# A change to a kernel

A Trainium2 kernel in raw Bass. Each change is traced through the code before it is run; then its result is given, and at the end why.

## The inputs

From the reference program:

~~~python
D_MODEL = 1024
BATCH = 1
SEQ = 256
DEPTH = 1
N_MIXERS = 2
EPS = 1e-5
CONV_WIDTH = 31
CONF_INNER = D_MODEL
SSM_EXPAND = 2
D_INNER = SSM_EXPAND * D_MODEL
SSM_HEAD_DIM = 64
SSM_HEADS = D_INNER // SSM_HEAD_DIM
SSM_GROUPS = 8
SSM_STATE = 128
SSM_CONV = 4
SSD_CHUNK = 128
SSM_CONV_DIM = D_INNER + 2 * SSM_GROUPS * SSM_STATE
SSM_IN_WIDTH = 2 * D_INNER + 2 * SSM_GROUPS * SSM_STATE + SSM_HEADS
N_EXPERTS = 32
TOP_K = 4
D_FF = D_MODEL
SWIGLU_LIMIT = 7.0
SWIGLU_ALPHA = 1.702
MOE_BLOCK = 256
kernel_name = 'hybrid_conformer_mamba2_moe_adaln'
~~~

The reference program's inputs, by name, type and shape:

~~~text
x: float32 [1, 256, 1024]
c: float32 [1, 1024]
ada_w: float32 [1, 1024, 6144]
ada_b: float32 [1, 6144]
mix_norm_g: float32 [1, 1024]
ffn_norm_g: float32 [1, 1024]
conf_pw1_w: float32 [1, 1024, 2048]
conf_pw1_b: float32 [1, 2048]
conf_dw_w: float32 [1, 31, 1024]
conf_dw_b: float32 [1, 1024]
conf_ln_g: float32 [1, 1024]
conf_ln_b: float32 [1, 1024]
conf_pw2_w: float32 [1, 1024, 1024]
conf_pw2_b: float32 [1, 1024]
ssm_in_w: float32 [0, 1024, 6176]
ssm_conv_w: float32 [0, 4, 4096]
ssm_conv_b: float32 [0, 4096]
ssm_dt_bias: float32 [0, 32]
ssm_a_log: float32 [0, 32]
ssm_d: float32 [0, 32]
ssm_norm_g: float32 [0, 2048]
ssm_out_w: float32 [0, 2048, 1024]
router_w: float32 [1, 1024, 32]
router_b: float32 [1, 32]
exp_w1: float32 [1, 32, 1024, 2048]
exp_b1: float32 [1, 32, 2048]
exp_w2: float32 [1, 32, 1024, 1024]
exp_b2: float32 [1, 32, 1024]
final_norm_g: float32 [1024]
~~~

## The kernel

This version passes the check below. Parts that the changes do not touch are left out, as marked.

~~~python
from contextlib import ExitStack
import concourse.bass as bass
from concourse import mybir
F32 = mybir.dt.float32
BF16 = mybir.dt.bfloat16
I32 = mybir.dt.int32
U32 = mybir.dt.uint32
ALU = mybir.AluOpType
ACT = mybir.ActivationFunctionType
AX = mybir.AxisListType
P = 128
EPS = 1e-5
LIMIT = 7.0
ALPHA = 1.702
TOP_K = 4
NARROW = 64
WIDE = 128
RING = 12
UNROLL = 2
PE_TAPS, PE_TAPS_LAST = 3, 9
POOL_TAPS, POOL_TAPS_LAST = 12, 10
DIAGS = PE_TAPS + PE_TAPS_LAST
def build_trunk(nc, x, c, ada_w, ada_b, mix_g, ffn_g, pw1_w, pw1_b, dw_w, dw_b, ln_g, ln_b,
                pw2_w, pw2_b, router_w, router_b, exp_w1, exp_b1, exp_w2, exp_b2, final_g, out):
    T, D = x.shape[1], x.shape[2]
    E = router_w.shape[2]
    F = exp_w2.shape[2]
    TAPS = dw_w.shape[1]
    PAD = TAPS - 1
    KT = D // P
    TT = T // P
    H = F // 2
    EXTRA = 8
    NCH = 12
    GROUPS = 3
# ... lines 36 to 41 left out
    CH_EXP = len(stream)
    assert E == 32 and T == 2 * WIDE and D == 1024 and NCH == RING and CH_EXP % RING == 0
    ctx = ExitStack()
    with ctx:
        def sb(name, shape, dt=F32):
            return ctx.enter_context(nc.sbuf_tensor(name, shape, dt))
        def sem(name):
            return ctx.enter_context(nc.semaphore(name))
        def share(t):
            on_pe = PE_TAPS_LAST if t == KT - 1 else PE_TAPS
            return on_pe, on_pe + (POOL_TAPS_LAST if t == KT - 1 else POOL_TAPS)
        diags_to = [sum(share(u)[0] for u in range(t + 1)) for t in range(KT)]
        def pairs(t):
            return (share(t)[1] - share(t)[0]) // 2
# ... lines 56 to 86 left out
        def pair(n):
            return products[:, n % 2, :, :]
# ... lines 89 to 99 left out
        g2half = sb("g2half", [P, H])
        g2full = sb("g2full", [P, D])
        rw = sb("rw", [P, KT, E])
        rb = sb("rb", [E, 1])
        ident = sb("ident", [P, P])
        mean_of = sb("mean_of", [P, P])
        ones_bf = sb("ones_bf", [P, P], BF16)
        before = sb("before", [P, P], BF16)
# ... lines 108 to 142 left out
        bank = [ctx.enter_context(nc.psum_tensor(f"bank{n}", [P, 512], F32)) for n in range(8)]
        S_PS = [bank[6:8], bank[4:6]]
# ... lines 145 to 176 left out
        def w_slot(n):
            return ring[:, n % RING, :]
        def chunk_in(n):
            return landed[n % RING], 16 * (n // RING + 1)
        def widths(eng, it):
            return [eng.value_load(wide[0:1, bass.ds(it * UNROLL + j, 1)], min_val=0, max_val=1)
                    for j in range(UNROLL + 2)]
        def either(eng, is_wide, emit):
            with eng.If(is_wide > 0):
                emit(True)
            with eng.Else():
                emit(False)
        @block.sync
        def _(sp):
            def row(v, at, k):
                sp.dma_start(vrow[at:at + k, :], v.rearrange("(r b) -> r b", b=P)).then_inc(s_vec, 16)
# ... lines 193 to 205 left out
            for n, (what, k) in enumerate(stream):
# ... lines 207 to 222 left out
                if n == RING - 1:
                    sp.dma_start(g2full[:, :], ada_b[0, 5 * D:6 * D].partition_broadcast(P)).then_inc(s_g2b, 16)
                    for g in range(4):
                        sp.dma_start(b2f[g * E:(g + 1) * E, :],
# ... lines 227 to 229 left out
            def expert(i, e):
                for q in range(NCH):
                    sp.wait_ge(used, i * NCH + (CH_EXP + q - RING + 1))
                    if q < KT:
                        dst = w_slot(q)
                        src = w1_rows[bass.ds(e, 1), q, :, :].rearrange("e p n -> (e p) n")
                    else:
                        dst = w_slot(q).rearrange("p (a n) -> p a n", a=2)
                        src = w2_rows[bass.ds(e, 1), q - KT, :, :, :].rearrange("e p a n -> (e p) a n")
                    sp.dma_start(dst, src).then_inc(landed[q], 16)
# ... lines 240 to 253 left out
        def _(pool):
            n = [0]
            def step(ins):
                n[0] += 1
                ins.then_inc(pool_s, 1)
            added = [0]
            step(pool.memset(ident[:, :], 0.0))
            step(pool.memset(pick[:, :, :], 0.0))
            step(pool.memset(before[:, :], 1.0))
            pool.wait_ge(pool_s, 3)
            pool.affine_select(out=ident[:, :], in_=ident[:, :], compare_op=ALU.not_equal, fill=1.0,
                               base=0, pattern=[[-1, P]], channel_multiplier=1).then_inc(s_const, 1)
            for r in range(2):
# ... lines 267 to 270 left out
            pool.iota(iota_w[:, :, :], pattern=[[WIDE, 2], [1, WIDE]], base=0, channel_multiplier=0,
                      allow_small_or_imprecise_dtypes=True).then_inc(s_const, 1)
            pool.iota(iota_n[:, :, :], pattern=[[0, 2], [1, NARROW]], base=0, channel_multiplier=0,
                      allow_small_or_imprecise_dtypes=True).then_inc(s_const, 1)
            pool.iota(iota_e[:, :], pattern=[[1, E]], base=0, channel_multiplier=0,
                      allow_small_or_imprecise_dtypes=True).then_inc(s_const, 1)
            for t in range(KT):
                sums = poolsum[:, t % 2, :, :]
# ... lines 279 to 292 left out
        def _(a):
            n = [0]
            def step(ins):
                n[0] += 1
                ins.then_inc(act_s, 1)
                return n[0]
# ... lines 299 to 306 left out
            def squares(lo, hi, src):
                return a.activation(scratch[:, lo:hi, :], src[:, lo:hi, :], ACT.Square)
# ... lines 309 to 312 left out
            def sqrt(k, b):
                a.wait_ge(p_st, k)
                a.wait_ge(s_const_v, 1)
                a.activation(root, bank[b][:, 0:T], ACT.Sqrt, bias=eps[:, 0:1]).then_inc(s_root, 1)
            sqrt(1, 6)
            def modrow_out(g):
                a.wait_ge(used, number["ada", g * KT + KT - 1] + 1)
                if g:
                    a.wait_ge(p_row, g)
                a.activation(modrow, bank[7][:, :], ACT.Copy).then_inc(s_row, 1)
            modrow_out(0)
            def diagonals(t):
                if t >= 2:
                    a.wait_ge(p_taps, t - 1)
                for m in range(share(t)[0]):
                    s = (t % 2) * PE_TAPS + m
                    a.activation(diag[:, s, :], ident[:, :], ACT.Copy,
                                 scale=dwcol[:, t * TAPS + m:t * TAPS + m + 1]).then_inc(s_diag, 1)
            made = [0]
# ... lines 332 to 393 left out
            def high(b):
                t, d0 = b // 2, (b % 2) * 512
                a.wait_ge(p_h2, b + 1)
                a.activation(hsplit[:, 0, t, d0:d0 + 512], bank[1 + b][:, :], ACT.Copy).then_inc(s_hi, 1)
# ... lines 398 to 409 left out
            def xg_out(cnt, b, w):
                a.wait_ge(xg_done, cnt)
                if w:
                    a.activation(xg[:, b, 0:4, :], bank[4][:, :].rearrange("p (k s) -> p k s", k=4), ACT.Copy)
                    a.activation(xg[:, b, 4:8, :], bank[5][:, :].rearrange("p (k s) -> p k s", k=4),
                                 ACT.Copy).then_inc(xg_ready, 1)
                else:
                    a.activation(xg[:, b, :, 0:NARROW], bank[4][:, :].rearrange("p (k s) -> p k s", k=KT),
                                 ACT.Copy).then_inc(xg_ready, 1)
            def oT_out(cnt, b):
                a.wait_ge(oT_done, cnt)
                a.activation(onehotT[:, b, :, :], bank[6][:, 0:TT * P].rearrange("p (t s) -> p t s", t=TT),
                             ACT.Copy).then_inc(oT_ready, 1)
            def sigmoids(i2, w):
                c = H if w else H // 2
                for h in range(2):
                    a.wait_ge(g_clamped, i2 + (h + 1))
                    a.activation(act[:, h * c:(h + 1) * c], g_lim[h][:, 0:c], ACT.Sigmoid,
                                 scale=ALPHA).then_inc(sig_ready, 1)
            def actT_out(i2, w, h):
                q = 4 if w else 2
                a.wait_ge(aT_done, i2 + (h + 1))
                a.activation(actT[:, q * h:q * h + q, :],
                             bank[5 - h][:, 0:q * P].rearrange("p (q s) -> p q s", q=q), ACT.Copy).then_inc(aT_ready, 1)
            def item(it, j, ws):
                i, i2 = it * UNROLL, it * (2 * UNROLL) + 2 * j
                either(a, ws[j + 1], lambda w: sigmoids(i2, w))
                either(a, ws[j + 2], lambda w: xg_out(i + (j + 2), 1 - j, w))
                either(a, ws[j + 1], lambda w: actT_out(i2, w, 0))
                oT_out(i + (j + 2), 1 - j)
                either(a, ws[j + 1], lambda w: actT_out(i2, w, 1))
# ... lines 441 to 449 left out
            with a.If(more > 0):
                with a.Fori(0, more) as i:
                    with a.If(i > 0):
                        oT_out(i + (E + 1), 0)
                        xg_out(i + (E + 1), 0, True)
                    sigmoids(i * 2 + 2 * E, True)
                    for h in range(2):
                        actT_out(i * 2 + 2 * E, True, h)
            for t in range(TT):
                a.wait_ge(s_sum, 1)
# ... lines 460 to 465 left out
        def _(v):
            n = [0]
            def step(ins):
                n[0] += 1
                ins.then_inc(dve, 1)
                return n[0]
            def link(ins):
                v.wait_ge(dve, step(ins))
# ... lines 474 to 485 left out
            for b in range(3):
                step(v.tensor_copy(bsel[E * b:E * b + E, 0:E], ident[0:E, 0:E]))
            v.wait_ge(p_dw, 1)
            v.tensor_copy(dwcol[:, :], bank[1][:, 0:KT * TAPS]).then_inc(v_dw, 1)
# ... lines 490 to 495 left out
            def rstd_out(k):
                v.wait_ge(s_root, k)
                v.reciprocal(rstd, root).then_inc(s_rstd, 1)
                v.wait_ge(s_rstd, k)
            def over_tiles(ap, k):
                return ap.unsqueeze(1).to_broadcast([P, k, T])
# ... lines 502 to 505 left out
            def modulation(g):
                v.wait_ge(p_row, g + 1)
                turned = bank[0][:, :].rearrange("p (q j r) -> p j q r", q=4, j=4)[:, :, :, 0]
                v.tensor_tensor(modcol[:, g, :].rearrange("p (j q) -> p j q", j=4), turned,
                                vcol[:, AB + 16 * g:AB + 16 * g + 16].rearrange("p (j q) -> p j q", j=4),
                                ALU.add).then_inc(s_mod, 1)
                v.wait_ge(s_mod, g + 1)
# ... lines 513 to 530 left out
            def gated(t):
                v.wait_ge(s_glu, t + 1)
                v.scalar_tensor_tensor(out=upad[:, t, PAD:], in0=bank[1 + t % 2][:, 0:T],
                                       scalar=vcol[:, PB1 + t:PB1 + t + 1], in1=glu[:, t % 2, :],
                                       op0=ALU.add, op1=ALU.mult).then_inc(s_u, 1)
# ... lines 536 to 555 left out
            def others_taps(t):
                v.wait_ge(p_taps, t + 1)
                link(v.tensor_tensor(conv[:, t, :], conv[:, t, :], bank[3 + t % 2][:, 0:T], ALU.add))
                v.wait_ge(g_taps, t + 1)
                v.tensor_tensor(conv[:, t, :], conv[:, t, :], poolsum[:, t % 2, 0, :], ALU.add).then_inc(s_conv, 1)
# ... lines 561 to 582 left out
            for r in range(2):
                step(v.tensor_tensor(g2full[:, r * H:(r + 1) * H], bank[6 + r][:, :],
                                     g2full[:, r * H:(r + 1) * H], ALU.add))
            v.wait_ge(dve, n[0])
            for r in range(2):
                step(v.tensor_copy(g2half[64 * r:64 * r + 64, :], g2full[64 * r:64 * r + 64, r * H:(r + 1) * H]))
            for m in range(KT):
                v.wait_ge(s_y2, m + 1)
# ... lines 591 to 625 left out
            def rest_of(b):
                t, d0 = b // 2, (b % 2) * 512
                v.wait_ge(s_hi, b + 1)
                v.tensor_tensor(rest[b], bank[1 + b][:, :], hsplit[:, 0, t, d0:d0 + 512], ALU.subtract
                                ).then_inc(s_rest, 1)
            def low(b):
                t, d0 = b // 2, (b % 2) * 512
                v.wait_ge(s_mid, b + 1)
                v.tensor_tensor(hsplit[:, 2, t, d0:d0 + 512], rest[b], hsplit[:, 1, t, d0:d0 + 512],
                                ALU.subtract).then_inc(s_lov, 1)
# ... lines 636 to 650 left out
            def select(i, b, w, second=0):
                iota = iota_w[:, second, :] if w else iota_n[:, :, :].rearrange("p a s -> p (a s)")
                m = WIDE if w else NARROW
                for t in range(TT):
                    v.tensor_scalar(onehot[:, b, t, :], iota, slot[:, t, bass.ds(i, 1)], None,
                                    ALU.is_equal).then_inc(sel_ready, 1)
                    v.tensor_scalar(onehot_bf[:, b, t, 0:m], iota[:, 0:m], slot[:, t, bass.ds(i, 1)], None,
                                    ALU.is_equal).then_inc(sel_ready, 1)
                v.tensor_copy(bias_of[:, b, 0:m], bsel[:, bass.ds(i, 1)].to_broadcast([3 * E, m])
                              ).then_inc(sel_ready, 1)
# ... lines 661 to 680 left out
            def take_b2():
                v.wait_ge(p_b2, 1)
                v.wait_ge(s_x2c, 4)
                for t in range(TT):
                    for r in range(2):
                        ins = v.tensor_tensor(acc[:, t, r * H:(r + 1) * H], acc[:, t, r * H:(r + 1) * H],
                                              S_PS[t][r][:, :], ALU.add)
                ins.then_inc(acc_done, 1)
            def accumulate(i2, i, t):
                v.wait_ge(sc_done, i2 + t + 1)
                for r in range(2):
                    ins = v.scalar_tensor_tensor(out=acc[:, t, r * H:(r + 1) * H], in0=S_PS[t][r][:, :],
                                                 scalar=gate[:, t, bass.ds(i, 1)],
                                                 in1=acc[:, t, r * H:(r + 1) * H], op0=ALU.mult, op1=ALU.add)
                ins.then_inc(acc_done, 1)
            def activations(i2, w):
                c = H if w else H // 2
                ps = [[bank[2 * h + n][:, :] if w else bank[n][:, h * c:(h + 1) * c] for n in range(2)]
                      for h in range(2)]
                for h in range(2):
                    v.tensor_scalar(g_lim[h][:, 0:c], ps[h][0], LIMIT, None, ALU.min).then_inc(g_clamped, 1)
                if w:
                    for h in range(2):
                        v.tensor_scalar(u_lim[h][:, 0:c], ps[h][1], LIMIT, -LIMIT, ALU.min,
                                        ALU.max).then_inc(u_clamped, 1)
                for h in range(2):
                    if not w:
                        v.tensor_scalar(u_lim[h][:, 0:c], ps[h][1], LIMIT, -LIMIT, ALU.min,
                                        ALU.max).then_inc(u_clamped, 1)
                    v.wait_ge(u_clamped, i2 + (h + 1))
                    v.wait_ge(g_clamped, i2 + (h + 1))
                    v.scalar_tensor_tensor(out=u_lim[h][:, 0:c], in0=u_lim[h][:, 0:c], scalar=1.0,
                                           in1=g_lim[h][:, 0:c], op0=ALU.add, op1=ALU.mult).then_inc(mid_act, 1)
                    v.wait_ge(mid_act, i2 + (h + 1))
                    v.wait_ge(sig_ready, i2 + (h + 1))
                    v.tensor_tensor(act[:, h * c:(h + 1) * c], act[:, h * c:(h + 1) * c], u_lim[h][:, 0:c],
                                    ALU.mult).then_inc(act_ready, 1)
            def y_out(w):
                if w:
                    v.tensor_tensor(ysb[:, 0, :], bank[2][:, :], g2full[:, 0:H], ALU.mult)
                    v.tensor_tensor(ysb[:, 1, :], bank[3][:, :], g2full[:, H:], ALU.mult).then_inc(y_ready, 1)
                else:
                    v.tensor_tensor(ysb[:, 0, :], bank[2][:, :], g2half[:, :], ALU.mult).then_inc(y_ready, 1)
            def item(it, j, ws):
                i, i2 = it * UNROLL, it * (2 * UNROLL) + 2 * j
                ch = it * (UNROLL * NCH) + (CH_EXP + NCH * j)
                def select_next(w):
                    v.wait_ge(used, ch - 4)
                    select(i + (j + 1), 1 - j, w)
                either(v, ws[j + 2], select_next)
                for t in range(TT):
                    accumulate(i2, i + j, t)
                def middle(w):
                    v.wait_ge(used, ch + KT)
                    activations(i2, w)
                    v.wait_ge(used, ch + NCH)
                    y_out(w)
                either(v, ws[j + 1], middle)
            link(v.tensor_scalar(first[:, :], iota_e[:, :], -1.0, float(E), ALU.mult, ALU.add))
            link(v.tensor_tensor(first[:, :], first[:, :], over[:, :], ALU.mult))
            link(v.max(order[:, :], first[:, :]))
            v.tensor_scalar(eidx[:, :], order[0:1, :], -1.0, float(E), ALU.mult, ALU.add).then_inc(x_sp, 1)
            v.wait_ge(x_sp, 1)
            e0 = v.value_load(eidx[0:1, 0:1], min_val=0, max_val=E)
            step(v.tensor_scalar(slot[:, :, E:E + 1], slot[:, :, bass.ds(e0, 1)], float(-WIDE), None, ALU.add))
            step(v.tensor_copy(bsel[:, E:E + 1], bsel[:, bass.ds(e0, 1)]))
            take_b2()
            v.wait_ge(dve, n[0])
            v.wait_ge(acc_done, 1)
            with v.Fori(0, E // UNROLL) as it:
                ws = widths(v, it)
                for j in range(UNROLL):
                    item(it, j, ws)
            for t in range(TT):
                accumulate(2 * E, E, t)
            more = v.value_load(extras[0:1, 0:1], min_val=0, max_val=EXTRA)
            with v.If(more > 0):
                with v.Fori(0, more) as i:
                    e = v.value_load(eidx[0:1, bass.ds(i, 1)], min_val=0, max_val=E - 1)
                    with v.If(i > 0):
                        select(e, 0, True, second=1)
                    v.wait_ge(used, i * NCH + (CH_EXP + E * NCH + KT))
                    activations(i * 2 + 2 * E, True)
                    v.wait_ge(used, i * NCH + (CH_EXP + E * NCH + NCH))
                    y_out(True)
                    for t in range(TT):
                        accumulate(i * 2 + (2 * E + 2), e + 1, t)
                    v.wait_ge(acc_done, i * 2 + (2 * E + 5))
                    v.tensor_copy(most[:, :], eps[:, :]).then_inc(x_sel, 1)
                    v.wait_ge(x_sel, i + 1)
            with v.Else():
                v.wait_ge(acc_done, 2 * E + 3)
            v.tensor_copy(frstd[:, 0:1], eps[:, :]).then_inc(s_sum, 1)
            v.wait_ge(s_fng, 16)
            for t in range(TT):
                v.wait_ge(s_fr, t + 1)
                v.reciprocal(frstd[:, t:t + 1], fin[:, t:t + 1]).then_inc(s_ff, 1)
                v.wait_ge(s_ff, t + 1)
                v.scalar_tensor_tensor(out=acc[:, t, :], in0=acc[:, t, :], scalar=frstd[:, t:t + 1], in1=fng,
                                       op0=ALU.mult, op1=ALU.mult).then_inc(s_fin, 1)
        @block.tensor
        def _(pe):
            mm, tr = pe.matmul, pe.transpose
            pe.wait_ge(s_const, 7)
            pe.wait_ge(s_vec, 16 * 9)
            tr(bank[0][:, 0:120], vrow[0:120, :], ident[0:120, 0:120]).then_inc(p_vec, 1)
            pe.wait_ge(s_dw, 16)
            for k in range(KT):
                ins = tr(bank[1][:, k * TAPS:(k + 1) * TAPS], dwrow[:, k * P:(k + 1) * P], ident[0:TAPS, 0:TAPS])
            ins.then_inc(p_dw, 1)
            pe.wait_ge(s_x, 16)
            for k in range(KT):
                for t in range(TT):
                    ins = tr(bank[2 + k // 2][:, (k % 2) * T + t * P:(k % 2) * T + (t + 1) * P],
                             acc[:, t, k * P:(k + 1) * P], ident[:, :])
                if k % 2:
                    ins.then_inc(p_x, 1)
            def mean(b, src, k):
                return mm(bank[b][:, 0:T], mean_of[:, :], src[:, k, :], start=(k == 0), stop=(k == KT - 1))
            pe.wait_ge(s_const_v, 1)
            for k in range(KT):
                if k % 4 == 0:
                    pe.wait_ge(s_sq, k // 4 + 1)
                ins = mean(6, scratch, k)
            ins.then_inc(p_st, 1)
            def ada(kk):
                g, k = kk // KT, kk % KT
                n = number["ada", kk]
                pe.wait_ge(*chunk_in(n))
                if k == 0 and g:
                    pe.wait_ge(s_row, g)
                for j in range(4):
                    ins = mm(bank[7][32 * j:32 * j + 32, :], cwide[:, k, :], w_slot(n)[:, 512 * j:512 * j + 512],
                             start=(k == 0), stop=(k == KT - 1))
                ins.then_inc(used, 1)
            def turn_row(g):
                pe.wait_ge(s_row, g + 1)
                if g:
                    pe.wait_ge(s_mod, g)
                for q in range(4):
                    ins = tr(bank[0][:, q * P:(q + 1) * P], modrow[:, q * P:(q + 1) * P], ident[:, :])
                ins.then_inc(p_row, 1)
            pe.wait_ge(s_cwide, 1)
            pe.wait_ge(v_vec, 1)
            pe.wait_ge(v_dw, 1)
            for k in range(KT):
                ada(k)
            turn_row(0)
            def taps(t):
                pe.wait_ge(s_u, t + 1)
                pe.wait_ge(s_diag, diags_to[t])
                if t >= 2:
                    pe.wait_ge(s_conv, t - 1)
                last = share(t)[0] - 1
                for m in range(last + 1):
                    ins = mm(bank[3 + t % 2][:, 0:T], diag[:, (t % 2) * PE_TAPS + m, :], upad[:, t, m:m + T],
                             start=(m == 0), stop=(m == last))
                ins.then_inc(p_taps, 1)
            for t in range(KT):
                n = number["pw1", t]
                pe.wait_ge(*chunk_in(n))
                w = w_slot(n).rearrange("p (h k n) -> p h k n", h=2, k=KT)
                if t >= 2:
                    pe.wait_ge(s_u, t - 1)
                for h in range(2):
                    for k in range(KT):
                        if t == 0 and h == 0:
                            pe.wait_ge(s_h, k + 1)
                        ins = mm(bank[1 + t % 2][:, h * T:(h + 1) * T], w[:, h, k, :], hT[:, k, :],
                                 start=(k == 0), stop=(k == KT - 1))
                ins.then_inc(used, 1)
                if t:
                    taps(t - 1)
            for k in range(8):
                ada(KT + k)
            taps(KT - 1)
            for k in range(8, KT):
                ada(KT + k)
            for k in range(KT):
                pe.wait_ge(s_conv, k + 1)
                ins = mean(5, conv, k)
            ins.then_inc(p_st, 1)
            turn_row(1)
            for k in range(4):
                ada(2 * KT + k)
            pe.wait_ge(s_root, 1)
            for k in range(KT):
                pe.wait_ge(s_sq, 2 + k // 2 + 1)
                ins = mean(6, scratch, k)
            ins.then_inc(p_st, 1)
            for k in range(4, KT):
                ada(2 * KT + k)
            for m in range(KT):
                if m == 2:
                    turn_row(2)
                    pe.wait_ge(s_root, 2)
                    for r in range(2):
                        ins = mm(bank[6 + r][:, :], pick[:, r, :], modrow, start=True, stop=True)
                    ins.then_inc(p_g2, 1)
                n = number["pw2", m // 2]
                if m % 2 == 0:
                    pe.wait_ge(*chunk_in(n))
                w = w_slot(n).rearrange("p (k n) -> p k n", k=KT)
                if m >= 4:
                    pe.wait_ge(s_y2, m - 3)
                for k in range(KT):
                    if m == 0:
                        pe.wait_ge(s_silu, k + 1)
                    ins = mm(bank[1 + m % 4][:, 0:T], w[:, k, (m % 2) * P:(m % 2 + 1) * P], conv[:, k, :],
                             start=(k == 0), stop=(k == KT - 1))
                ins.then_inc(used if m % 2 else p_pw2, 1)
            def keep_warm(n):
                for _ in range(n):
                    mm(bank[5][:, :], ident[:, :], g2full[:, 0:512], start=True, stop=True)
            pe.wait_ge(s_cent, 4)
            for k in range(KT):
                pe.wait_ge(s_sq, 6 + k + 1)
                ins = mean(5, scratch, k)
            ins.then_inc(p_st, 1)
            for b in range(4):
                t, d0 = b // 2, (b % 2) * 4
                for k in range(4):
                    ins = tr(bank[1 + b][:, k * P:(k + 1) * P], xT[:, d0 + k, t * P:(t + 1) * P], ident[:, :])
                ins.then_inc(p_x2, 1)
            pe.wait_ge(s_rw, 32)
            for k in range(KT):
                pe.wait_ge(s_h2v if k % 2 else s_h2, k // 2 + 1)
                ins = mm(bank[6][0:E, 0:T], rw[:, k, :], hT[:, k, :], start=(k == 0), stop=(k == KT - 1))
            ins.then_inc(p_log, 1)
            pe.wait_ge(s_logT, 1)
            for t in range(TT):
                ins = tr(bank[7][:, t * E:(t + 1) * E], logT[:, t * P:(t + 1) * P], ident[0:E, 0:E])
            ins.then_inc(p_log2, 1)
            for b in range(4):
                t, d0 = b // 2, (b % 2) * 4
                pe.wait_ge(s_x2c, b + 1)
                for k in range(4):
                    ins = tr(bank[1 + b][:, k * P:(k + 1) * P], hT[:, d0 + k, t * P:(t + 1) * P], ident[:, :])
                ins.then_inc(p_h2, 1)
            pe.wait_ge(s_mask, 1)
            pos = bank[0]
            mm(pos[:, 0:E], before[:, :], mask_bf[:, 0, :], start=True, stop=True)
            mm(pos[:, E:2 * E], ones_bf[:, :], mask_bf[:, 0, :], start=True, stop=False)
            mm(pos[:, E:2 * E], before[:, :], mask_bf[:, 1, :], start=False, stop=True)
            mm(pos[:, 2 * E:3 * E], ones_bf[:, :], mask_bf[:, 0, :], start=True, stop=False)
            mm(pos[:, 2 * E:3 * E], ones_bf[:, :], mask_bf[:, 1, :], start=False, stop=True).then_inc(p_pos, 1)
            def turn_onehot(b):
                for t in range(TT):
                    ins = tr(bank[6][:, t * P:(t + 1) * P], onehot[:, b, t, :], ident[:, :])
                ins.then_inc(oT_done, 1)
            def gather(b, w):
                m = WIDE if w else NARROW
                per = 512 // m
                for k in range(KT):
                    for part in range(3):
                        for t in range(TT):
                            ins = mm(bank[4 + k // per][:, k % per * m:(k % per + 1) * m],
                                     hsplit[:, part, t, k * P:(k + 1) * P], onehot_bf[:, b, t, 0:m],
                                     start=(part == 0 and t == 0), stop=(part == 2 and t == TT - 1))
                ins.then_inc(xg_done, 1)
            def scatter(b, w):
                for t in range(TT):
                    for r in range(2):
                        if w:
                            ins = mm(S_PS[t][r][:, :], onehotT[:, b, t, :], ysb[:, r, :], start=True, stop=True)
                        else:
                            ins = mm(S_PS[t][r][:, :], onehotT[64 * r:64 * r + 64, b, t, :],
                                     ysb[64 * r:64 * r + 64, 0, :], start=True, stop=True)
                    ins.then_inc(sc_done, 1)
            def arrived(i, q):
                pe.wait_ge(landed[q], i * 16 + 16 * (CH_EXP // RING + 1))
                return w_slot(q)
            def up_bias(b, w):
                for n in range(2):
                    for h in range(2):
                        m, dst = (WIDE, bank[2 * h + n][:, :]) if w else (NARROW, bank[n][64 * h:64 * h + 64, :])
                        mm(dst, bias_of[:, b, 0:m], b1s[:, n * F + h * H:n * F + (h + 1) * H],
                           start=True, stop=False)
            def up(i, b, w, ks):
                for k in ks:
                    wk = arrived(i, k)
                    for n in range(2):
                        for h in range(2):
                            m, dst = (WIDE, bank[2 * h + n][:, :]) if w else (NARROW, bank[n][64 * h:64 * h + 64, :])
                            ins = mm(dst, xg[:, b, k, 0:m], wk[:, n * F + h * H:n * F + (h + 1) * H],
                                     start=False, stop=(k == KT - 1))
                    ins.then_inc(used, 1)
            def down(i, i2, w):
                q = 4 if w else 2
                def turn_act(h):
                    pe.wait_ge(act_ready, i2 + (h + 1))
                    for n in range(q):
                        ins = tr(bank[5 - h][:, n * P:(n + 1) * P], act[:, (h * q + n) * P:(h * q + n + 1) * P],
                                 ident[:, :])
                    ins.then_inc(aT_done, 1)
                turn_act(0)
                if w:
                    pe.wait_ge(g_clamped, i2 + 2)
                    pe.wait_ge(u_clamped, i2 + 2)
                pe.wait_ge(aT_ready, i2 + 1)
                for f in range(KT):
                    if f == 1:
                        turn_act(1)
                    if f == q:
                        pe.wait_ge(aT_ready, i2 + 2)
                    wk = arrived(i, KT + f // 2) if f % 2 == 0 else wk
                    for r in range(2):
                        if w:
                            dst, lhsT = bank[2 + r][:, :], actT[:, f, :]
                        else:
                            dst, lhsT = bank[2][64 * r:64 * r + 64, :], actT[:, f % 4, 64 * (f // 4):64 * (f // 4) + 64]
                        ins = mm(dst, lhsT, wk[:, f % 2 * D + r * H:f % 2 * D + (r + 1) * H],
                                 start=(f == 0), stop=(f == KT - 1))
                    if f % 2:
                        ins.then_inc(used, 1)
            def item(it, j, ws):
                i, i2, b = it * UNROLL, it * (2 * UNROLL) + 2 * j, j
                i = i + j
                pe.wait_ge(xg_ready, i + 1)
                pe.wait_ge(oT_ready, i + 1)
                def first(w):
                    if w:
                        pe.wait_ge(y_ready, i + 1)
                    up_bias(b, w)
                    up(i, b, w, range(2))
                either(pe, ws[j + 1], first)
                pe.wait_ge(y_ready, i + 1)
                pe.wait_ge(acc_done, i2 + 1)
                either(pe, ws[j], lambda w: scatter(1 - b, w))
                either(pe, ws[j + 1], lambda w: up(i, b, w, range(2, KT)))
                pe.wait_ge(sel_ready, i * 5 + 10)
                pe.wait_ge(acc_done, i2 + 3)
                either(pe, ws[j + 2], lambda w: gather(1 - b, w))
                turn_onehot(1 - b)
                pe.wait_ge(xg_ready, i + 2)
                either(pe, ws[j + 1], lambda w: down(i, i2, w))
            pe.wait_ge(s_tab, 1)
            w0 = pe.value_load(wide[0:1, 1:2], min_val=0, max_val=1)
            keep_warm(4)
            pe.wait_ge(sel_ready, 5)
            turn_onehot(0)
            pe.wait_ge(s_lo, 2)
            pe.wait_ge(s_lov, 2)
            either(pe, w0, lambda w: gather(0, w))
            pe.wait_ge(s_gate, TT)
            for t in range(TT):
                ins = tr(bank[7][:, t * P:(t + 1) * P], gate4[:, t, :, :].rearrange("p r e -> p (r e)"), ident[:, :])
            ins.then_inc(p_gT, 1)
            pe.wait_ge(s_gT, 1)
            pe.wait_ge(s_b2g, 1)
            pe.wait_ge(oT_ready, 1)
            pe.wait_ge(xg_ready, 1)
            for r in range(2):
                for t in range(TT):
                    g = (2 * r + t) * E
                    ins = mm(S_PS[t][r][:, :], gateT4[g:g + E, t * P:(t + 1) * P], b2g[g:g + E, :],
                             start=True, stop=True)
            ins.then_inc(p_b2, 1)
            with pe.Fori(0, E // UNROLL) as it:
                ws = widths(pe, it)
                for j in range(UNROLL):
                    item(it, j, ws)
            wl = pe.value_load(wide[0:1, E:E + 1], min_val=0, max_val=1)
            pe.wait_ge(y_ready, E + 1)
            pe.wait_ge(oT_ready, E + 1)
            pe.wait_ge(xg_ready, E + 1)
            pe.wait_ge(acc_done, 2 * E + 1)
            either(pe, wl, lambda w: scatter(1, w))
            more = pe.value_load(extras[0:1, 0:1], min_val=0, max_val=EXTRA)
            with pe.If(more > 0):
                with pe.Fori(0, more) as i:
                    with pe.If(i > 0):
                        pe.wait_ge(sel_ready, i * 5 + 5 * (E + 1))
                        pe.wait_ge(acc_done, i * 2 + (2 * E + 3))
                        turn_onehot(0)
                        gather(0, True)
                    pe.wait_ge(xg_ready, i + (E + 1))
                    pe.wait_ge(y_ready, i + (E + 1))
                    up_bias(0, True)
                    up(i + E, 0, True, range(KT))
                    pe.wait_ge(acc_done, i * 2 + (2 * E + 3))
                    down(i + E, i * 2 + 2 * E, True)
                    pe.wait_ge(y_ready, i + (E + 2))
                    pe.wait_ge(oT_ready, i + (E + 1))
                    scatter(0, True)
_INS = ["x", "c", "ada_w", "ada_b", "mix_norm_g", "ffn_norm_g", "conf_pw1_w", "conf_pw1_b", "conf_dw_w",
        "conf_dw_b", "conf_ln_g", "conf_ln_b", "conf_pw2_w", "conf_pw2_b", "router_w", "router_b",
        "exp_w1", "exp_b1", "exp_w2", "exp_b2", "final_norm_g"]
def kernel(**inputs):
    import numpy as np
    import concourse.bacc as bacc
    from concourse.bass_utils import run_bass_kernel_spmd
    nc = bacc.Bacc("TRN2", target_bir_lowering=False, num_devices=1)
    arrays, args = {}, []
    for name in _INS:
        arr = np.ascontiguousarray(inputs[name])
        arrays[f"in_{name}"] = arr
        args.append(nc.dram_tensor(f"in_{name}", arr.shape, mybir.dt.from_np(arr.dtype), kind="ExternalInput").ap())
    out = nc.dram_tensor("out", inputs["x"].shape, F32, kind="ExternalOutput").ap()
    build_trunk(nc, *args, out)
    r = run_bass_kernel_spmd(nc, [arrays], core_ids=[0])
    return r.results[0]["out"]
~~~

## The check

Each version is built for the chip and then run in the instruction-level simulator with its race detector on. The run must end, and the outputs must be finite and agree with the reference within bounds. A version can fail by a data race, a semaphore race, a deadlock, NaN or inf, wrong values, a read of memory that it has not written, or a refusal by the build. The simulator fills memory that was never written with NaN and refuses most reads of bytes that still belong to an earlier tile.

## Change 1, to the kernel above

~~~diff
--- before.py
+++ after.py
@@ -902,6 +902,7 @@
                 for k in range(4):
                     ins = tr(bank[1 + b][:, k * P:(k + 1) * P], xT[:, d0 + k, t * P:(t + 1) * P], ident[:, :])
                 ins.then_inc(p_x2, 1)
+            keep_warm(1)
             pe.wait_ge(s_rw, 32)
             for k in range(KT):
                 pe.wait_ge(s_h2v if k % 2 else s_h2, k // 2 + 1)
~~~

### Trace

1. The single hunk adds `keep_warm(1)` on the tensor queue, after the loop that ends `ins.then_inc(p_x2, 1)` and before `pe.wait_ge(s_rw, 32)`. One pass of `mm(bank[5][:, :], ident[:, :], g2full[:, 0:512], start=True, stop=True)` is issued there. It touches PSUM bank 5 (all 128 partitions, 512 fp32 columns) as a write, and `ident` and `g2full[:, 0:512]` as reads. No semaphore is added or waited on.

2. Name and legality. `def keep_warm(n)` stands above the new call, before `pe.wait_ge(s_cent, 4)`, so the name exists. `ident` is [128,128] F32 and `g2full` is a [128, D] F32 tensor. The output is 512 fp32 columns, 2048 bytes, exactly one bank. The same shapes are used by the existing `keep_warm(4)`. The operands are legal: both from SBUF, fp32 into PSUM, a 128-column stationary operand. No new space is allocated.

3. Is `g2full` written by then? It is filled by the `partition_broadcast` DMA (`s_g2b`) and then summed by Vector: `step(v.tensor_tensor(g2full[:, r * H:(r + 1) * H], bank[6 + r][:, :], ...))`, followed by `v.wait_ge(dve, n[0])`. Those stand before Vector's loop `v.wait_ge(s_y2, m + 1)`, m = 0..7. The tensor queue reaches the new call only after `s_cent` is 4 and `s_sq` reaches 6 + 7 + 1 = 14. The increments of `s_cent` are in lines left out, so the exact chain cannot be read. The squares counted there stand for the state after pw2, whose residual update is after the g2full sum in Vector's order. This read is probably ordered, and the verdict does not need it.

4. What does bank 5 hold at the new call? The preceding tensor code is, in order:
   - `pe.wait_ge(s_cent, 4)`
   - for k = 0..7, `pe.wait_ge(s_sq, 6 + k + 1)` (7, 8, ..., 14) and `ins = mean(5, scratch, k)`
   - `ins.then_inc(p_st, 1)`
   - for b = 0..3, four transposes into `bank[1 + b]`, that is banks 1, 2, 3, 4, each with `p_x2`.

   `mean(5, ...)` writes `bank[5][:, 0:T]`, columns 0 to 255. This is the fourth increment of `p_st`: the earlier ones follow `mean(6, scratch)`, `mean(5, conv)` and `mean(6, scratch)`.

5. Who reads that mean? ScalarE's `sqrt(k, b)` is `a.wait_ge(p_st, k)` and then `a.activation(root, bank[b][:, 0:T], ACT.Sqrt, ...)` with `s_root`. The printed call is `sqrt(1, 6)`; the later calls are left out. The fourth statistic exists only in bank 5 and the tensor engine cannot read PSUM, so some ScalarE or Vector instruction must read `bank[5][:, 0:256]` after `p_st` is 4. By the helper's shape it is the square root.

6. Does any wait on the tensor queue stand between that reader and the new write? From the `p_st` increment to the new call there are sixteen transposes into banks 1 to 4 and not one `wait_ge`. The last waits before are `s_sq` at 14 and `s_cent` at 4, both needed to produce the mean, so both precede its reader. The most recent printed `s_root` wait is `pe.wait_ge(s_root, 2)` in the m == 2 trip, which belongs to the third statistic. Waits that would follow from the normalised values, `s_h2` and `s_h2v`, come after the added line. Nothing orders the read before the write.

7. Can the sixteen transposes stand in for an order? They delay the new write in time only. ScalarE starts when `p_st` is met and has its own queue; the engines synchronise only through semaphores. The Trainium skill's PSUM page says that a TensorE write and another engine's access to one bank and quadrant must be guarded, and that such an overlap raises a collision. Here the bytes also overlap: columns 0 to 255 are in both accesses.

8. Contrast with the existing `keep_warm(4)`. It stands after `pe.wait_ge(s_h2v if k % 2 else s_h2, ...)` and `pe.wait_ge(s_tab, 1)`, where the normalised rows that depend on the statistic have already been made. The reader of bank 5 is finished there. The new place has no such wait.

9. Other effects. Banks 1 to 4 with the x2 transposes, bank 6 with the logits and the semaphore counts are unchanged. Nothing waits on the new matmul, so no deadlock follows. The stale value risk exists only if ScalarE is late; the unordered pair exists on every schedule.

10. Forecast: the race detector reports the write of bank 5 by the added matmul against the unread or in-progress read of the fourth mean. Wrong values would be only a possible later effect.

Verdict before the run: it fails with a data race (chance of passing: 4 in 100).

### Result

The version failed with a data race.

~~~text
PsumBankConflict: PSUM bank conflict (core 0): Activation READ(bank5) and the earlier PE WRITE(bank5) both use PSUM bank 5, partitions 0-31, and nothing orders them: the earlier instruction is PE instruction #406 and engine Activation is only synchronized with PE instructions through #389.
Prior Instruction I-2685 :  PE Matmult out=[dt.float32@bank5_set:[[512, 128], [1, 512]]] in=[dt.float32@g2full_set:[[1024, 128], [1, 512]], dt.float32@ident_set:[[128, 128], [1, 128]]] start_tensor_calc=True stop_tensor_calc=True tile_size=(128, 128) tile_position=(0, 0) 
Current Instruction I-823 : ACT Activation wait:S[const_v_ready]>=1 out=[dt.float32@onehotT_set:[[512, 128], [1, 256]]] in=[dt.float32@bank5_set:[[512, 128], [1, 256]], dt.float32@eps_set:[[1, 128], [1, 1]], 1, 0] func=ActivationFunctionType.Sqrt  update:S[root_ready]++1
~~~

## Trying a fix

Step 6 found this: PE #389 is the last matmul of `mean(5, scratch, k)`, sixteen transposes follow, and #406 is the added matmul. Activation's `Sqrt` on `bank5` raises `root_ready`, likely to 3, since `s_root` 2 guards the third statistic. The added call needs that wait.

~~~diff
--- before.py
+++ after.py
@@ -903,4 +903,5 @@
                     ins = tr(bank[1 + b][:, k * P:(k + 1) * P], xT[:, d0 + k, t * P:(t + 1) * P], ident[:, :])
                 ins.then_inc(p_x2, 1)
+            pe.wait_ge(s_root, 3)
             keep_warm(1)
             pe.wait_ge(s_rw, 32)
~~~

The added matmul now follows the square root's completion, so the read of bank 5 precedes the write, and later uses of the bank are already ordered. The risk is the count: a left-out square root of the second statistic would make 3 too early, and a lower total would deadlock. The existing waits for 1 and 2 before bank 6 is reused fit one root each for the first and third statistics. The square root needs only work issued before the wait. Chance of passing: 91 in 100.

The patched version passed the check.

The run confirms that waiting for `s_root` 3 ends the conflict on bank 5 without a deadlock; the patched version was not run on a chip. The patch cures the fault and keeps the added matmul in its place. The count 3 was inferred, since the later square roots are in left-out lines. The patch gives up the overlap of the warm-up with the square root. No other printed place needs mending.

## Why change 1 failed

The deciding rule is in the Trainium skill's PSUM page: two engines on one bank and quadrant need a semaphore between them. The existing `keep_warm(4)` comes after the `s_h2`/`s_h2v` waits and `s_tab`; their increments are in left-out lines, but the unchanged kernel passes the check, which agrees with these waits ordering it after the square root. A run on a chip could fail too: with a collision error, or, if ScalarE is late, an overwritten statistic.

The trace in hindsight. Step 6 decided it and holds: no `wait_ge` stands between the `p_st` increment and the new write. Steps 5 and 6 rested on left-out lines for two points: that the reader is a square root, and that `s_root` at 2 belongs to the third statistic. The result settles the first. The pass of the patched version, which waits for 3, agrees with the second. Step 3's doubt about `g2full` was not the reported fault; the patched version reads the same columns, after the added wait, and met no objection.

To carry over. When a dummy matmul is moved or added, find the last value in its target PSUM bank and check that the tensor queue has waited on something following that value's reader; intervening matmuls to other banks give no such order.
